# A change to a kernel

A Trainium2 kernel in Tile. Each change is traced through the code before it is run; then its result is given, and at the end why.

## The inputs

From the reference program:

~~~python
D_MODEL = 1024
BATCH = 1
SEQ = 256
DEPTH = 2
SSM_WIDTH = 512
SSM_GROUP = 16
SSM_GROUPS = SSM_WIDTH // SSM_GROUP
SSM_STATE = 64
LOG_DT_MIN = math.log(1e-3)
LOG_DT_MAX = math.log(1e-1)
ATTN_HEADS = 8
HEAD_DIM = 64
ATTN_WIDTH = ATTN_HEADS * HEAD_DIM
Q_BLOCK = 128
D_FF = 2816
FFN_RES = 0.5
N_SUB = 3
RMS_EPS = 1e-6
IN_WIDTH = SSM_WIDTH + 3 * ATTN_WIDTH + ATTN_HEADS + 2 * D_MODEL
kernel_name = "hybrid_s5_fox_macaron_adaln"
_drawn_inputs = setup_inputs
def setup_inputs(seed: int = 0) -> dict:
    key = jax.random.key(seed)
    ks = jax.random.split(key, 24)
    f32 = jnp.float32
    nrm = lambda k, shape, s: jax.random.normal(k, shape, f32) * s
    D, G, P, N = D_MODEL, SSM_GROUPS, SSM_STATE, SSM_GROUP
    a_im_init = jnp.pi * jnp.arange(P, dtype=f32)
    return {
        "x": nrm(ks[0], (BATCH, SEQ, D), 1.0),
        "c": nrm(ks[1], (BATCH, D), 1.0),
        "mod_w": nrm(ks[2], (DEPTH, D, N_SUB * 3 * D), 0.5 * D ** -0.5),
        "mod_b": nrm(ks[3], (DEPTH, N_SUB * 3 * D), 0.01),
        "norm_pre": 1.0 + nrm(ks[4], (DEPTH, N_SUB, D), 0.02),
        "norm_post": 1.0 + nrm(ks[5], (DEPTH, N_SUB, D), 0.02),
        "ffn_w_in": nrm(ks[6], (DEPTH, 2, D, 2 * D_FF), D ** -0.5),
        "ffn_w_out": nrm(ks[7], (DEPTH, 2, D_FF, D), D_FF ** -0.5),
        "mix_w_in": nrm(ks[8], (DEPTH, D, IN_WIDTH), D ** -0.5),
        "forget_b": 3.0 + nrm(ks[9], (DEPTH, ATTN_HEADS), 0.5),
        "ssm_a_re": -0.5 + nrm(ks[10], (DEPTH, G, P), 0.01),
        "ssm_a_im": a_im_init + nrm(ks[11], (DEPTH, G, P), 0.01),
        "ssm_log_dt": jax.random.uniform(ks[12], (DEPTH, G), f32, LOG_DT_MIN, LOG_DT_MAX),
        "ssm_b_re": nrm(ks[13], (DEPTH, G, P, N), (2 * N) ** -0.5),
        "ssm_b_im": nrm(ks[14], (DEPTH, G, P, N), (2 * N) ** -0.5),
        "ssm_c_re": nrm(ks[15], (DEPTH, G, N, P), (2 * P) ** -0.5),
        "ssm_c_im": nrm(ks[16], (DEPTH, G, N, P), (2 * P) ** -0.5),
        "ssm_d": nrm(ks[17], (DEPTH, SSM_WIDTH), 1.0),
        "glu_w": nrm(ks[18], (DEPTH, SSM_WIDTH, 2 * D), SSM_WIDTH ** -0.5),
        "attn_w_out": nrm(ks[19], (DEPTH, ATTN_WIDTH, D), ATTN_WIDTH ** -0.5),
        "mix_w_out": nrm(ks[20], (DEPTH, D, D), D ** -0.5),
    }
def setup_inputs(seed=0):
    import zlib
    import numpy as np
    out = dict(_drawn_inputs(seed))
    spreads = {}
    factors = {'mod_b': 2.841,
     'norm_pre': 4.477,
     'norm_post': 5.63,
     'ssm_a_re': 64.0,
     'ssm_a_im': 27.776,
     'ssm_log_dt': 30.368,
     'ssm_b_re': 38.92,
     'ssm_b_im': 39.496,
     'ssm_c_re': 37.52,
     'ssm_c_im': 38.72}
    for name, (base, spread) in spreads.items():
        noise = np.random.default_rng([zlib.crc32(name.encode()), seed]).standard_normal(out[name].shape)
        drawn = base * np.exp(spread * noise) if base else spread * noise
        out[name] = __import__('jax').numpy.asarray(drawn.astype(out[name].dtype))
    for name, factor in factors.items():
        out[name] = (out[name] * factor).astype(out[name].dtype)
    return out
~~~

## The kernel

This version passes the check below. Parts that the changes do not touch are left out, as marked.

~~~python
import numpy as np
import concourse.bacc as bacc
import concourse.bass as bass
import concourse.tile as tile
from concourse import bass_utils, mybir
F32 = mybir.dt.float32
F32R = mybir.dt.float32r
I32 = mybir.dt.int32
AF = mybir.ActivationFunctionType
ALU = mybir.AluOpType
AX = mybir.AxisListType
P = 128
D = 1024
SEQ = 256
NL = 2
# ... lines 16 to 19 left out
DH = 64
# ... lines 21 to 23 left out
MAGIC = 12582912.0
RAW = 8
SLOTS = 42
AHEAD = 4
HELD = 4
# ... lines 29 to 35 stand in the diff
    if s != 1:
        f = s // 2
        fi = lambda i: [("fi", l, f, i, j) for j in range(4)]
        fo = lambda i: [("fo", l, f, 2 * i), ("fo", l, f, 2 * i + 1)]
        if first:
# ... lines 41 to 45 left out
            for i in range(2, NU):
                out += fi(i)
                if i - 2 < NU - TAIL:
                    out += fo(i - 2)
        for i in range(NU - TAIL, NU):
# ... lines 51 to 61 stand in the diff
    return [("mod", l, s, r, b) for b in range(8)]
def stream_order():
    order = []
    first = [("mod", 0, 0, r, k) for k in range(8) for r in (1, 0)]
    order += first[0:4]
    for j in range(4):
        for i in range(4):
            order += [("fi", 0, 0, i, j)] + first[4 + 4 * j + i:5 + 4 * j + i]
    mods = [
# ... lines 71 to 77 left out
    mods[2] += vec(1, 2, 1) + vec(1, 2, 0)
    for g in range(6):
        l, s = divmod(g, 3)
        w = sub_weights(l, s, g == 0)
        m = mods[g]
        lo, hi = SPREAD[0 if g == 0 else 1 + s % 2]
        hi += len(w)
        at = [lo + (hi - lo) * i // len(m) for i in range(len(m))]
        n = 0
        for i, key in enumerate(w):
            while n < len(m) and at[n] <= i:
                order.append(m[n])
                n += 1
            order.append(key)
        assert n == len(m)
    return order
# ... lines 94 to 107 left out
        self.plan, self.gen, self.rank, self.done = plan, gen, rank, False
        plan.tasks.append(self)
        self.at = 0.0
# ... lines 111 to 122 left out
class Plan:
# ... lines 124 to 129 left out
    def ready(self, deps, eng=None):
        at = lambda t, e: 0.0 if e == eng else t
# ... lines 132 to 155 left out
            self.times[x.tensor.name] = t + (2.0 if eng == "dma" else self.LATENCY), eng
# ... lines 157 to 162 left out
    def pick(self, until):
        now = self.clk["pe"]
        best, soon = None, {}
        for t in sorted(self.tasks, key=lambda t: t.rank):
            eng, at = t.request()
            if eng in (None, "pe"):
                continue
            at = max(at, self.clk[eng])
# ... lines 171 to 174 left out
            at = max(at, now)
            if at <= until and (best is None or at < best[0]):
                best = at, t
        return best and best[1]
    def pace(self):
        while not self.busy:
            t = self.pick(self.clk["pe"])
            if t is None:
                return
            self.run(t)
    def advance(self, cond):
        while not cond():
            t = self.pick(1e9)
            assert t is not None
            self.run(t)
    def finish(self, task):
        while not task.done:
            if task.eng == "pe":
                self.clk["pe"] = max(self.clk["pe"], task.at)
                self.run(task)
            else:
                self.advance(lambda: task.done or task.eng == "pe")
    def tick(self):
        for t in list(self.tasks):
            eng, at = t.request()
            if eng == "pe" and at <= self.clk["pe"] + 0.2:
                self.run(t)
class Part:
    def __init__(self, plan, request, run, rank):
        self.request, self.run, self.get_rank = request, run, rank
        plan.tasks.append(self)
    rank = property(lambda self: self.get_rank())
class Stream:
# ... lines 208 to 214 stand in the diff
        ahead = lambda: 1 if len(self.fresh) < AHEAD else 4
        Part(self.plan, self.hi_at, self.hi, ahead)
        Part(self.plan, self.lo_at, self.lo, ahead)
# ... lines 218 to 224 stand in the diff
            kb.nc.sync.dma_start(t, self.ws[self.dma])
# ... lines 226 to 233 stand in the diff
        key, t = self.raw.pop(0)
        hi = self.kb.r4("hi", F32R)
        self.kb.nc.scalar.activation(hi, t, AF.Copy)
        self.split.append((key, t, hi))
        self.pump()
    def lo_at(self):
        return ("dve", self.plan.ready([self.split[0][2]])) if self.split else (None, 0.0)
    def lo(self):
        key, t, hi = self.split.pop(0)
        lo = self.kb.r4("lo", F32R)
        self.kb.nc.vector.tensor_tensor(lo, t, hi, op=ALU.subtract)
        self.live[key] = hi, lo
        self.fresh.add(key)
        self.over.append(self.plan.clk["dve"])
    def mod_at(self):
        return ("dve", self.plan.ready([self.mods[0][1]])) if self.mods else (None, 0.0)
    def mod_rank(self):
        if self.mods and self.mods[0][0][1:3] == (0, 0) and self.mods[0][0][3] < 2:
            return 0
        return self.hurry if self.hurry is not None else 1 if len(self.mods) >= HELD else 3
    def mod(self):
        self.kb.mod_piece(*self.mods.pop(0))
        self.over.append(self.plan.clk["dve"])
        self.pump()
    def need(self, key):
        if key not in self.live:
            self.plan.advance(lambda: key in self.live)
        self.fresh.discard(key)
# ... lines 262 to 267 stand in the diff
        self.vector = Timed(plan, "dve", nc.vector)
        self.scalar = Timed(plan, "act", nc.scalar)
        self.gpsimd = Timed(plan, "pool", nc.gpsimd)
        self.sync = Timed(plan, "dma", nc.sync)
        self.raw = nc
class Kern:
# ... lines 274 to 280 stand in the diff
        self.n += 1
        return self.r4p.tile(list(shape), dtype, tag="r4", name=f"{name}_{self.n}")
    def sm(self, name, w=16):
        self.n += 1
        return self.smp.tile([P, 16], F32, tag="sm", name=f"{name}_{self.n}")[:, 0:w]
    def psum(self, name):
        self.n += 1
        return self.psp.tile([P, D], F32, tag="ps", name=f"{name}_{self.n}")
    def task(self, gen, rank=0):
        return Task(self.plan, gen, rank)
    def finish(self, task):
        self.plan.finish(task)
    def tick(self):
        self.plan.tick()
    def mm3(self, out, lh, ll, rh, rl, first, last):
        mm = self.nc.tensor.matmul
        mm(out, lh, rh, start=first, stop=False)
        mm(out, lh, rl, start=False, stop=False)
        mm(out, ll, rh, start=False, stop=last)
    def mod_piece(self, key, t):
# ... lines 301 to 305 left out
        v.scalar_tensor_tensor(t, t, 1.0, self.crow, op0=ALU.mult, op1=ALU.mult, accum_out=col[:, b:b + 1])
        if i < 2:
            if r == 0:
                self.task(self.first_block(b))
# ... lines 310 to 313 left out
        self.vecs.add(i)
# ... lines 315 to 317 left out
    def mod_finish(self, l, s, r, bs):
        v = self.nc.vector
        i, n = 9 * l + 3 * s + r, 3 * l + s
        at = lambda t, k: t[:, 8 * k + bs.start:8 * k + bs.stop]
        col = at(self.mc, i)
        v.tensor_tensor(col, col, at(self.mb, i), op=ALU.add)
# ... lines 324 to 331 left out
        ps = self.psum("gT")
# ... lines 333 to 338 left out
        self.st.hurry = 0
        self.plan.advance(lambda: i in self.rows)
        self.finish(self.rows[i])
        self.st.hurry = None
# ... lines 343 to 364 left out
        nc.vector.tensor_tensor(t, y, rows[0], op=ALU.mult)
# ... lines 366 to 386 left out
        self.xr[m, k] = self.plan.clk["dve"] + self.plan.LATENCY
    def pre_split(self, m, xn, l, s):
        nc = self.nc
        pt = self.psum("xt")
# ... lines 391 to 395 left out
        for k in range(8):
            sl = slice(k * P, k * P + P)
            nc.scalar.activation(self.xh[:, m, k, :], pt[:, sl], AF.Identity, bias=self.mc[:, c + k:c + k + 1])
            hi.append(self.plan.clk["act"] + self.plan.LATENCY)
        def split():
            for k in range(8):
                yield "dve", hi[k]
                sl = slice(k * P, k * P + P)
                nc.vector.scalar_tensor_tensor(self.xl[:, m, k, :], pt[:, sl], self.mc[:, c + k:c + k + 1],
                                               self.xh[:, m, k, :], op0=ALU.add, op1=ALU.subtract)
                self.x_done(m, k)
        self.task(split())
    def first_block(self, k):
# ... lines 409 to 415 left out
        nc.scalar.activation(self.xh[:, :, k, :], src, AF.Identity, bias=b, scale=a)
        nc.scalar.activation(f, src, AF.Identity, bias=b, scale=a)
        yield "dve", self.plan.clk["act"] + self.plan.LATENCY
        nc.vector.tensor_tensor(self.xl[:, :, k, :], f, self.xh[:, :, k, :], op=ALU.subtract)
        for m in range(2):
            self.x_done(m, k)
    def transpose_split(self, m, src):
        nc = self.nc
        pt = self.psum("mt")
        for k in range(8):
            self.xr.pop((m, k), None)
            nc.tensor.transpose(pt[:, k * P:(k + 1) * P], src[k // 4][:, (k % 4) * P:(k % 4) * P + P], self.ident)
        def split():
            for b in range(2):
                s = slice(512 * b, 512 * b + 512)
# ... lines 431 to 439 stand in the diff
    def ffn_in(self, units):
        l, f = self.l, self.s // 2
        pss = {i: self.psum(f"f{i}") for i in units}
        for j in range(4):
            for i in units:
                ps = pss[i]
                key = ("fi", l, f, i, j)
                wh, wl = self.st.need(key)
# ... lines 448 to 454 left out
                if j == 3:
                    self.ht[i] = self.task(self.ffn_act(i, pss.pop(i)))
                self.st.done(key)
    def ffn_act(self, i, ps):
        nc = self.nc
        yield "act", ps
        sg = self.r4("sg")[:, 0:512]
        nc.scalar.activation(sg, ps[:, 0:512], AF.Silu)
        yield "dve", sg
        nc.vector.tensor_tensor(sg, sg, ps[:, 512:1024], op=ALU.mult)
        ht = self.r4("ht", F32R)
        yield "act", sg
        nc.scalar.activation(ht[:, 0:512], sg, AF.Copy)
        yield "dve", ht
        nc.vector.tensor_tensor(ht[:, 512:1024], sg, ht[:, 0:512], op=ALU.subtract)
        self.ht[i] = ht
    def unit(self, i):
        if isinstance(self.ht[i], Task):
            self.finish(self.ht[i])
        return self.ht[i]
    def ffn_nat(self, i, m, hook=None):
        nc = self.nc
        mm = nc.tensor.matmul
        if m == 0:
            self.fps[i] = [self.psum(f"n{i}"), self.r4("hn"), None]
        ps, h, _ = self.fps[i]
# ... lines 481 to 502 left out
    def ffn_turn(self, i, m):
        nc = self.nc
        ps, h, t = self.fps[i]
# ... lines 506 to 512 left out
        def split():
# ... lines 514 to 522 left out
    def out_piece(self, y, lh, ll, w, first, last):
        mm = self.nc.tensor.matmul
        wh, wl = w
        for n in range(2):
            mm(y[:, 512 * n:512 * n + 512], lh, wh[:, 512 * n:512 * n + 512], start=first, stop=False)
        for n in range(2):
            mm(y[:, 512 * n:512 * n + 512], lh, wl[:, 512 * n:512 * n + 512], start=False, stop=False)
        for n in range(2):
            mm(y[:, 512 * n:512 * n + 512], ll, wh[:, 512 * n:512 * n + 512], start=False, stop=last)
    def ffn_out(self, i, ms):
        l, f = self.l, self.s // 2
        ht = self.unit(i)
        for c in range(2):
            key = ("fo", l, f, 2 * i + c)
            w = self.st.need(key)
            if c == 1 and len(ms) == 2:
                self.tick()
            for m in ms:
                a = c * 256 + m * P
                self.out_piece(self.y[m], ht[:, a:a + P], ht[:, 512 + a:512 + a + P], w,
                               i == 0 and c == 0, i == NU - 1 and c == 1)
            if ms[-1] == 1:
                self.st.done(key)
        if ms[-1] == 1:
            del self.ht[i]
    def ffn_begin(self, hook):
        self.fps, self.ht = {}, {}
        self.ffn_nat(0, 0)
        self.ffn_nat(1, 0, hook)
    def ffn_outs(self, i):
        if i == 0:
            self.y = [self.psum("y0"), self.psum("y1")]
        self.ffn_out(i, [0, 1])
    def ffn_body(self):
        self.ffn_turn(0, 0)
        self.ffn_nat(0, 1)
        self.tick()
        self.ffn_turn(1, 0)
        self.ffn_nat(1, 1)
        self.ffn_turn(0, 1)
        self.tick()
        for i in range(2, NU):
            self.ffn_in([i])
# ... lines 566 to 572 stand in the diff
            if i == NU - 4:
                self.st.hurry = 1
            self.tick()
    def ffn_first(self):
# ... lines 577 to 579 left out
        self.task(self.forget_w(), 2)
        self.tables = self.task(self.s5_tables(0), 2)
        for i in range(4, NU):
            self.ffn_outs(i - 4)
            self.ffn_in([i])
            if i == NU - 5:
                self.st.hurry = 1
            self.tick()
    def ffn_tail(self, m, hook=None):
        for i in range(NU - TAIL, NU):
            self.ffn_out(i, [m])
            if hook and i > NU - TAIL:
                hook(i == NU - 1)
    def proj_nat(self, out, c, m, hook=None):
        for j in range(4):
            key = ("mi", self.l, c, j)
            wh, wl = self.st.need(key)
            for kk in range(2):
# ... lines 598 to 600 left out
                mm = self.nc.tensor.matmul
                mm(out, lh, wh[:, w], start=k == 0, stop=False)
                mm(out, lh, wl[:, w], start=False, stop=False)
                mm(out, ll, wh[:, w], start=False, stop=k == 7)
            if m == 1:
                self.st.done(key)
            if hook:
                hook(j == 3)
    def proj_both(self, ps, c, hook=None):
        mm = self.nc.tensor.matmul
        for j in range(4):
            key = ("mi", self.l, c, j)
            wh, wl = self.st.need(key)
            for m in range(2):
                out = ps[:, 512 * m:512 * m + 512]
                for kk in range(2):
                    k = 2 * j + kk
                    w = slice(512 * kk, 512 * kk + 512)
                    lh, ll = self.x_parts(m, k)
                    mm(out, lh, wh[:, w], start=k == 0, stop=False)
                    mm(out, lh, wl[:, w], start=False, stop=False)
                    mm(out, ll, wh[:, w], start=False, stop=k == 7)
# ... lines 623 to 629 stand in the diff
            for kk in range(2):
                k = 2 * j + kk
                rh, rl = self.x_parts(None, k)
                for t in range(4):
# ... lines 634 to 647 stand in the diff
        self.mix_vg(0, hook)
    def gates(self, c, tiles, hook=None):
# ... lines 650 to 656 stand in the diff
        self.nc.sync.dma_start(t, self.scr[key])
        return t
    def mix_body(self):
        nc, l = self.nc, self.l
        mm = nc.tensor.matmul
        tri, ones = self.tri, self.ones
        self.mix_vg(1)
        self.tick()
        wf = self.consts[f"wf{l}"]
        pf = self.psum("f")
        for k in range(8):
            sl = slice(8 * k, 8 * k + 8)
# ... lines 669 to 788 stand in the diff
            for k in range(4):
                key = ("ao", l, k)
                w = self.st.need(key)
                a = k * 256 + m * P
# ... lines 793 to 822 stand in the diff
        self.y[m] = self.psum(f"ym{m}")
        for k in range(8):
            key = ("mo", self.l, k)
            w = self.st.need(key)
            self.out_piece(self.y[m], *self.x_parts(m, k), w, k == 0, k == 7)
            if m == 0 and k == 3:
                self.finish(self.merged)
                self.transpose_split(1, [t[:, 512:1024] for t in self.sga])
                self.sga = self.sgb = None
            if m == 1:
                self.st.done(key)
            if hook and k > 2:
                hook(k == 7)
    def log_sigmoid(self, ps):
# ... lines 837 to 839 left out
        v.tensor_tensor(x.rearrange("p (m h) -> p m h", m=2), ps[:, 0:16].rearrange("p (m h) -> p m h", m=2),
                        self.consts["fb"][:, None, 8 * self.l:8 * self.l + 8].to_broadcast([P, 2, 8]), op=ALU.add)
        v.scalar_tensor_tensor(a, x, -1.0, x, op0=ALU.mult, op1=ALU.max)
        nc.scalar.activation(e, a, AF.Exp, scale=-1.0)
        v.tensor_scalar(s, e, 2.0, None, op0=ALU.add)
        v.reciprocal(s, s)
        v.tensor_tensor(s, s, e, op=ALU.mult)
        v.tensor_tensor(z, s, s, op=ALU.mult)
        v.tensor_scalar(p, z, 1.0 / 15, None, op0=ALU.mult)
        for d in (13, 11, 9, 7, 5, 3):
            v.scalar_tensor_tensor(p, p, 1.0 / d, z, op0=ALU.add, op1=ALU.mult)
        v.scalar_tensor_tensor(p, p, 1.0, s, op0=ALU.add, op1=ALU.mult)
        v.tensor_scalar(x, x, 0.0, None, op0=ALU.min)
        v.scalar_tensor_tensor(x, p, -2.0, x, op0=ALU.mult, op1=ALU.add)
        return x
    def mask_nb(self):
        tt = self.nc.vector.tensor_tensor
        d0, p, d1 = (t.rearrange("p (h s) -> p h s", h=H) for t in self.nb)
        mask = self.mask[:, None, :].to_broadcast([P, H, P])
        tt(d0, p, mask, op=ALU.add)
        tt(d1, d1, mask, op=ALU.add)
    def scan(self, vr, vi, cs, out):
        nc = self.nc
        l = self.l
        c, s = cs
        v = nc.vector
        r = self.r4("r")
        rv = r.rearrange("p (j c) -> p j c", j=16)
        nc.gpsimd.tensor_copy(rv, self.sr4[:, l, :, None].to_broadcast([P, 16, 64]))
        nc.gpsimd.memset(rv[:, :, 0:1], 0.0)
        zr, zi, t, t2 = self.r4("zr"), self.r4("zi"), self.r4("t"), self.r4("t2")
        for o, a, b, op in ((zr, c, vr, ALU.mult), (t2, s, vr, ALU.mult), (t, s, vi, ALU.mult), (zi, c, vi, ALU.mult),
                            (zr, zr, t, ALU.add), (zi, zi, t2, ALU.subtract), (t, r, zr, None), (t2, r, zi, None),
                            (zr, c, t, ALU.mult), (zi, s, t2, ALU.mult), (zr, zr, zi, ALU.subtract),
                            (t2, c, t2, ALU.mult), (t, s, t, ALU.mult), (t2, t2, t, ALU.add)):
            yield "dve", a, b
            if op is None:
                v.tensor_tensor_scan(o, a, b, 0.0, op0=ALU.mult, op1=ALU.add)
            else:
                v.tensor_tensor(o, a, b, op=op)
        out += [zr, t2]
    def gelu(self, ys, out):
        nc = self.nc
        yg = self.r4("yg")
        psv = ys.rearrange("p (a b c) -> p a b c", a=4, b=4)
# ... lines 885 to 891 left out
        ygh, ygl = self.r4("ygh", F32R), self.r4("ygl", F32R)
        nc.scalar.activation(ygh, yg, AF.Copy)
        yield "dve", ygh
        nc.vector.tensor_tensor(ygl, yg, ygh, op=ALU.subtract)
        out += [ygh, ygl]
    def scores(self, jt, qt, kt):
        mm = self.nc.tensor.matmul
        ps = self.psum("sc")
        for h in range(2):
            s = slice(64 * h, 64 * h + 64)
            mm(ps[:, 512 * h:512 * h + 128], qt[s, 256 * jt:256 * jt + 128], kt[s, 256 * jt:256 * jt + 128],
               start=True, stop=True)
            mm(ps[:, 512 * h + 128:512 * h + 384], qt[s, 256 * jt + 128:256 * jt + 256], kt[s, 256 * jt:256 * jt + 256],
               start=True, stop=True)
        lg = self.r4("lg")
        return ps, lg, self.task(self.softmax(jt, ps, lg))
    def softmax(self, jt, ps, lg):
        nc = self.nc
        st = self.sm("st")
# ... lines 911 to 936 left out
    def probs_t(self, sc):
        nc = self.nc
        ps, lg, softmax = sc
        self.finish(softmax)
        for h in range(2):
            for b in range(3):
                o = slice(512 * h + 128 * b, 512 * h + 128 * b + 128)
                nc.tensor.transpose(ps[:, o], lg[:, o], self.ident)
        v2 = lambda t: t.rearrange("p (h s) -> p h s", h=2)[:, :, 0:384]
        nc.scalar.activation(v2(lg), v2(ps), AF.Copy)
    def values(self, jt, sc):
        nc = self.nc
        mm = nc.tensor.matmul
        ps, pt, _ = sc
        for h in range(2):
            hd = 2 * jt + h
            p = slice(64 * h, 64 * h + 64)
            b = 512 * h
            v0 = self.v[:, 64 * hd:64 * hd + 64]
            v1 = self.v[:, 512 + 64 * hd:512 + 64 * hd + 64]
            mm(ps[p, 384:512], v0, pt[:, b:b + 128], start=True, stop=True)
            mm(ps[p, 896:1024], v0, pt[:, b + 128:b + 256], start=True, stop=False)
            mm(ps[p, 896:1024], v1, pt[:, b + 256:b + 384], start=False, stop=True)
        src = ps.rearrange("p (m t) -> p m t", m=2)[:, :, 384:512]
        oh, ol = (t[:, 256 * jt:256 * jt + 256].rearrange("p (m t) -> p m t", m=2) for t in self.at)
        nc.scalar.activation(oh, src, AF.Copy)
        nc.vector.tensor_tensor(ol, src, oh, op=ALU.subtract)
    def s5_scalars(self):
# ... lines 965 to 968 left out
        used = [0]
# ... lines 970 to 976 left out
        are, aim, ldt = (self.s5p[:, i, :] for i in range(3))
# ... lines 978 to 1134 left out
    def spill(self, key, t, cols=slice(0, D)):
# ... lines 1136 to 1204 left out
    def s5_cq(self, l, qd):
        self.cd = []
        for c in range(2):
# ... lines 1208 to 1212 left out
            self.cd.append(d)
        for c, d in enumerate(self.cd):
            o = self.scr[("c", l, c, qd // 2)].rearrange("p (j x) -> p j x", j=8)[:, 4 * (qd % 2):4 * (qd % 2) + 4, :]
            self.nc.sync.dma_start(o, d[:, :, 1:5].rearrange("p j s g n -> p j (s g n)"))
    def s5_d(self, l, qd, kt):
        nc = self.nc
        mm = nc.tensor.matmul
        yield "pe", *self.cd
        ps = self.psum("D")
        for j in range(4):
            jj = 4 * qd + j
            for c in range(2):
                lhs = self.bd[c][jj // 8][:, P * (jj % 8) + 96:P * (jj % 8) + 128]
                mm(ps[32 * j:32 * j + 32, 0:P], lhs, self.cd[c][:, j, 0:4].rearrange("p s g n -> p (s g n)"),
                   start=c == 0, stop=c == 1)
        k = kt[:, P * qd:P * qd + P]
        nc.scalar.activation(k, ps[:, 0:P], AF.Copy)
        yield "dve", kt
        nc.vector.scalar_tensor_tensor(k[:, 0:32], self.consts["i32"], self.consts["dsk"][:, 4 * l + qd:4 * l + qd + 1],
                                       k[:, 0:32], op0=ALU.mult, op1=ALU.add)
    def s5_place(self, l, kt):
        k = kt.rearrange("p (q x) -> p q x", q=4)
        d = self.scr["d"][:, 16 * l:16 * l + 16, :].rearrange("p (q j) x -> p q j x", q=4)
# ... lines 1236 to 1238 left out
    def s5_tables(self, l):
        if l == 0:
            z = self.r4("zero")
            self.nc.gpsimd.memset(z[:, 0:96], 0.0)
            for s in range(1, 4):
# ... lines 1244 to 1251 stand in the diff
        kt = self.r4("kt")[:, 0:512]
        for q in range(4):
# ... lines 1254 to 1259 stand in the diff
        pool = tc.tile_pool
        with (tc.manual_schedule(engines=ENG), pool(name="cst", bufs=1) as cst, pool(name="r4p", bufs=SLOTS) as self.r4p,
              pool(name="smp", bufs=16) as self.smp,
              pool(name="psp", bufs=4, space=bass.MemoryType.PSUM) as self.psp):
            self.x = [cst.tile([P, D], F32, name=f"x{m}") for m in range(2)]
            self.xh = cst.tile([P, 2, 8, P], F32R, name="xh")
            self.xl = cst.tile([P, 2, 8, P], F32R, name="xl")
            self.crow = cst.tile([P, D], F32, name="crow")
            self.ident = cst.tile([P, P], F32, name="ident")
# ... lines 1269 to 1284 left out
            nc.sync.dma_start(self.ident, I["cm"][:, 3, :])
            nc.sync.dma_start(self.crow, I["c"].to_broadcast([P, D]))
            self.st = Stream(self, I["ws"], self.order)
            self.st.pump(2)
            nc.sync.dma_start(cols, I["cols"])
            self.st.pump()
# ... lines 1291 to 1296 left out
            for l in range(2):
                for h in range(2):
                    for c in range(2):
                        self.scr[("bt", l, c, h)] = tc.dram_tile([P, D], F32, name=f"sbt{l}{c}{h}")
                        self.scr[("c", l, c, h)] = tc.dram_tile([P, D], F32, name=f"sc{l}{c}{h}")
                    self.scr[("w", l, h)] = tc.dram_tile([P, D], F32, name=f"sw{l}{h}")
                self.scr[("nb", l)] = tc.dram_tile([16, P], F32, name=f"snb{l}")
                for r in range(3):
                    i = 9 * l + 3 * r + 2
                    self.scr[("g", i)] = tc.dram_tile([8 if i == 17 else 24, P], F32, name=f"sg{i}")
# ... lines 1307 to 1310 left out
            for m in range(2):
                r = self.rstd(self.sumsq(self.x[m], xn[m], "ssx"))
                nc.vector.tensor_scalar(xn[m], self.x[m], r, None, op0=ALU.mult)
                ps = self.psum("xnt")
                for k in range(8):
                    nc.tensor.transpose(ps[:, k * P:k * P + P], xn[m][:, k * P:k * P + P], self.ident)
# ... lines 1317 to 1320 left out
            nc.vector.tensor_scalar(cols[:, 144:240], cols[:, 144:240], ROOT, None, op0=ALU.mult)
# ... lines 1322 to 1325 left out
            def forget_w():
# ... lines 1327 to 1329 left out
                nc.scalar.activation(wfh, wf, AF.Copy)
                yield "dve", wfh
                nc.vector.tensor_tensor(wfl, wf, wfh, op=ALU.subtract)
# ... lines 1333 to 1335 left out
            xn = [None, None]
            for g in range(6):
                self.l, self.s = l, s = divmod(g, 3)
                nxt = divmod(g + 1, 3) if g < 5 else None
# ... lines 1340 to 1353 stand in the diff
                tail(1, self.hook(chain, lambda: self.pre_split(0, xn[0], *nxt)) if nxt else None)
                chain = self.task(self.chain(1, self.y[1], rows, xn[1]))
                self.y = rows = None
            self.finish(chain)
    def hook(self, task, go):
        state = [False]
        def call(last):
            if state[0]:
                return
            if not last and not (task.done and task.at <= self.plan.clk["pe"]):
                return
            self.finish(task)
            go()
            state[0] = True
        return call
def piece(a, key):
    kind, l = key[0], key[1]
    if kind == "mod":
        _, _, s, r, k = key
        v = 3 * s + r
        return a["mod_w"][l, :, D * v + P * k:D * v + P * k + P].T
    if kind == "fi":
        _, _, f, i, j = key
        w = a["ffn_w_in"][l, f, 256 * j:256 * j + 256].reshape(2, P, 2, FF)[:, :, :, 256 * i:256 * i + 256]
        return w.transpose(1, 0, 2, 3).reshape(P, D)
# ... lines 1379 to 1381 left out
    if kind == "mi":
        _, _, c, j = key
        w = a["mix_w_in"][l, 256 * j:256 * j + 256, CHUNK[c]:CHUNK[c] + 512].reshape(2, P, 512)
        return w.transpose(1, 0, 2).reshape(P, D)
    if kind == "gl":
# ... lines 1387 to 1392 left out
def layout(a, order):
    f32 = np.float32
    ws = np.empty((len(order), P, D), f32)
    for i, key in enumerate(order):
# ... lines 1397 to 1411 left out
    bt = lambda t: t.reshape(NL, 16, P, 16).transpose(0, 2, 1, 3).reshape(NL, P, 256)
    ct = lambda t: bt(np.ascontiguousarray(t.transpose(0, 1, 3, 2)))
# ... lines 1414 to 1419 left out
def kernel(**inputs):
    a = {k: np.asarray(v) for k, v in inputs.items()}
    order = stream_order()
    ins = layout(a, order)
    nc = bacc.Bacc("TRN2", target_bir_lowering=False, num_devices=1)
    I = {k: nc.dram_tensor(k, list(v.shape), F32, kind="ExternalInput").ap() for k, v in ins.items()}
# ... lines 1426 to 1432 left out
~~~

## The check

Each version is built for the chip and then run in the instruction-level simulator with its race detector on. The run must end, and the outputs must be finite and agree with the reference within bounds. A version can fail by a data race, a semaphore race, a deadlock, NaN or inf, wrong values, a read of memory that it has not written, or a refusal by the build. The simulator fills memory that was never written with NaN and refuses most reads of bytes that still belong to an earlier tile. Tile gives a tile its slot at its first write; tiles of one tag take their slots in the order in which the code first writes them, while other ready work may be reordered; a deadlock over slots is found when the kernel is built.

## Change 1, to the kernel above

~~~diff
--- before.py
+++ after.py
@@ -29,7 +29,8 @@
 DEEP = 10
 SPREAD = ((0, -10), (8, -18), (6, -10))
 HOLD = 0.6
-LIMITS = (12, 9)
+KEPT = {"ffn": 10, "mix0": 8, "mix1": 20, "mix2": 20, "mix3": 16, "mix4": 11}
+TABLES = (6, 13)
 ENG = {mybir.EngineType.PE, mybir.EngineType.DVE, mybir.EngineType.Activation, mybir.EngineType.SP, mybir.EngineType.Pool}
 CHUNK = {"u": 0, "q": 512, "k": 1024, "v": 1536, "ga0": 2056, "ga1": 2568, "gb0": 3080, "gb1": 3592}
 def sub_weights(l, s, first=False):
@@ -51,11 +52,11 @@
             out += fo(i)
         return out
     out = []
-    for c in ("v", "ga0", "u", "q", "k", "ga1", "gb0", "gb1"):
+    for c in ("v", "ga0", "q", "k", "u", "ga1", "gb0", "gb1"):
         out += [("mi", l, c, j) for j in range(4)]
+    out += [("ao", l, k) for k in range(4)]
     for n in range(2):
         out += [("gl", l, n, k) for k in range(4)]
-    out += [("ao", l, k) for k in range(4)]
     out += [("mo", l, k) for k in range(8)]
     return out
 def vec(l, s, r):
@@ -208,7 +209,7 @@
     def __init__(self, kb, ws, order):
         self.kb, self.ws, self.order, self.plan = kb, ws, order, kb.plan
         self.dma = 0
-        self.limit = LIMITS[0]
+        self.kept = KEPT["ffn"]
         self.hurry, self.over = None, []
         self.raw, self.mods, self.split = [], [], []
         self.live, self.fresh = {}, set()
@@ -218,7 +219,7 @@
         Part(self.plan, self.mod_at, self.mod, self.mod_rank)
     def pump(self, most=None):
         kb, most = self.kb, most or RAW
-        while self.dma < len(self.order) and len(self.raw) + len(self.mods) < most:
+        while self.dma < len(self.order) and len(self.raw) + len(self.mods) < most and self.used() < self.room():
             key = self.order[self.dma]
             t = kb.r4(f"raw{self.dma}")
             self.plan.floor = self.over[-DEEP] if len(self.over) >= DEEP else 0.0
@@ -226,8 +227,12 @@
             self.plan.floor = None
             (self.mods if key[0] == "mod" else self.raw).append((key, t))
             self.dma += 1
+    def used(self):
+        return len(self.raw) + len(self.mods) + 2 * (len(self.live) + len(self.split))
+    def room(self):
+        return SLOTS - self.kept - (TABLES[self.kb.stage] if self.kb.stage is not None else 0)
     def hi_at(self):
-        if not self.raw or len(self.live) + len(self.split) >= self.limit:
+        if not self.raw or self.used() >= self.room() and len(self.fresh) + len(self.split) > 1:
             return None, 0.0
         return "act", self.plan.ready([self.raw[0][1]])
     def hi(self):
@@ -262,6 +267,7 @@
         return self.live[key]
     def done(self, key):
         del self.live[key]
+        self.pump()
 class Engines:
     def __init__(self, plan, nc):
         self.tensor = Timed(plan, "pe", nc.tensor)
@@ -274,7 +280,7 @@
     def __init__(self, tc, I, out, order):
         self.plan = Plan()
         self.tc, self.nc, self.I, self.out = tc, Engines(self.plan, tc.nc), I, out
-        self.rows, self.vecs, self.xr = {}, {0, 1}, {}
+        self.rows, self.vecs, self.xr, self.stage = {}, {0, 1}, {}, None
         self.order = order
         self.n = 0
     def r4(self, name, dtype=F32, shape=(P, D)):
@@ -431,9 +437,9 @@
                 oh = self.xh[:, m, 4 * b:4 * b + 4, :].rearrange("p k t -> p (k t)")
                 ol = self.xl[:, m, 4 * b:4 * b + 4, :].rearrange("p k t -> p (k t)")
                 yield "act", pt
-                nc.scalar.activation(oh, pt[:, s], AF.Copy)
+                nc.scalar.activation(oh, pt[:, s], AF.Copy, scale=0.5)
                 yield "dve", self.plan.clk["act"] + self.plan.LATENCY
-                nc.vector.tensor_tensor(ol, pt[:, s], oh, op=ALU.subtract)
+                nc.vector.scalar_tensor_tensor(ol, pt[:, s], 0.5, oh, op0=ALU.mult, op1=ALU.subtract)
                 for k in range(4 * b, 4 * b + 4):
                     self.x_done(m, k)
         self.task(split())
@@ -566,7 +572,6 @@
             if i == 2:
                 self.ffn_turn(1, 1)
                 if self.s == 0:
-                    self.st.limit = LIMITS[1]
                     self.tables = self.task(self.s5_tables(1), 2)
             if i - 2 < NU - TAIL:
                 self.ffn_outs(i - 2)
@@ -623,7 +628,7 @@
             self.st.done(key)
             if hook:
                 hook(j)
-    def proj_t(self, ps, c):
+    def proj_t(self, ps, c, hook=None):
         for j in range(4):
             key = ("mi", self.l, c, j)
             wh, wl = self.st.need(key)
@@ -634,14 +639,17 @@
                     w = slice(kk * 512 + t * P, kk * 512 + t * P + P)
                     self.mm3(ps[:, t * 256:t * 256 + 256], wh[:, w], wl[:, w], rh, rl, k == 0 and t % 2 == 0, k == 7 and t % 2 == 1)
             self.st.done(key)
+            if hook:
+                hook(j)
     def mix_vg(self, m, hook=None):
         nc = self.nc
         ps = self.psum("vg")
         self.proj_nat(ps[:, 0:512], "v", m)
         nc.scalar.activation(self.v[:, 512 * m:512 * m + 512], ps[:, 0:512], AF.Copy)
         self.proj_nat(ps[:, 512:1024], "ga0", m, hook)
-        nc.scalar.activation(self.sga[0][:, 512 * m:512 * m + 512], ps[:, 512:1024], AF.Sigmoid)
+        nc.scalar.activation(self.sga[0][:, 512 * m:512 * m + 512], ps[:, 512:1024], AF.Tanh, scale=0.5)
     def mix_begin(self, hook):
+        self.st.kept = KEPT["mix0"]
         self.v = self.r4("v")
         self.sga = [self.r4("sga0")]
         self.sgb = []
@@ -650,7 +658,7 @@
         ps = self.psum(c)
         self.proj_both(ps, c, hook)
         t = self.r4(c)
-        self.nc.scalar.activation(t, ps, AF.Sigmoid)
+        self.nc.scalar.activation(t, ps, AF.Tanh, scale=0.5)
         tiles.append(t)
     def scratch_in(self, name, key):
         t = self.r4(name)
@@ -669,120 +677,82 @@
             self.mm3(pf[0:8, 0:256], wf[0][:, sl], wf[1][:, sl], *self.x_parts(None, k), k == 0, k == 7)
         ft = self.r4("ft")
         nc.vector.tensor_copy(ft[0:8, 0:256], pf[0:8, 0:256])
-        ps = self.psum("u")
-        self.proj_t(ps, "u")
-        u = self.r4("U")
-        psv = ps.rearrange("p (a c t) -> p a c t", a=4, t=4)
-        uv = u.rearrange("p (a b c) -> p a b c", a=4, b=4)
-        def spread():
-            for t in range(4):
-                for b in range(4):
-                    o, i = uv[32 * t:32 * t + 32, :, b, :], psv[32 * b:32 * b + 32, :, :, t]
-                    if b < 3:
-                        yield "act", ps
-                        nc.scalar.activation(o, i, AF.Copy)
-                    else:
-                        yield "dve", ps
-                        nc.vector.tensor_copy(o, i)
-        spread = self.task(spread())
+        ps = self.psum("q")
+        self.proj_t(ps, "q")
+        qt = self.r4("qt")
+        nc.scalar.activation(qt, ps, AF.Copy, scale=DH ** -0.5)
         self.tick()
         for m in range(2):
             nc.tensor.transpose(pf[:, 512 + 8 * m:520 + 8 * m], ft[0:8, P * m:P * m + P], self.ident[0:8, 0:8])
         lf = self.log_sigmoid(pf[:, 512:528])
-        self.finish(self.tables)
-        bt = [[self.scratch_in("bt", ("bt", l, c, h)) for h in range(2)] for c in range(2)]
-        dt = [self.r4("d") for h in range(2)]
-        for h in range(2):
-            nc.sync.dma_start(dt[h].rearrange("p (j x) -> p j x", j=8), self.scr["d"][:, 16 * l + 8 * h:16 * l + 8 * h + 8, :])
-        ps = self.psum("q")
-        self.proj_t(ps, "q")
-        qt = self.r4("qt")
-        nc.scalar.activation(qt, ps, AF.Copy, scale=DH ** -0.5)
+        ps = self.psum("k")
+        self.proj_t(ps, "k")
+        kt = self.r4("kt")
+        nc.scalar.activation(kt, ps, AF.Copy)
         ps = self.psum("cum")
         mm(ps[:, 0:8], tri, lf[:, 0:8], start=True, stop=True)
         mm(ps[:, 8:16], tri, lf[:, 8:16], start=True, stop=False)
         mm(ps[:, 8:16], ones, lf[:, 0:8], start=False, stop=True)
         self.cq = self.sm("cq")
         nc.vector.tensor_copy(self.cq, ps[:, 0:16])
+        self.tick()
+        self.st.kept = KEPT["mix1"]
+        pu = self.psum("u")
+        self.proj_t(pu, "u", lambda j: j == 0 and self.forget_rows(ps))
+        ps = None
+        u = self.r4("U")
+        spread = self.task(self.spread(pu, u))
+        self.finish(self.tables)
+        bt = [[self.scratch_in("bt", ("bt", l, c, h)) for h in range(2)] for c in range(2)]
+        dt = [self.r4("d") for h in range(2)]
+        for h in range(2):
+            nc.sync.dma_start(dt[h].rearrange("p (j x) -> p j x", j=8), self.scr["d"][:, 16 * l + 8 * h:16 * l + 8 * h + 8, :])
+        cs = [self.scratch_in("w", ("w", l, c)) for c in range(2)]
+        self.mask_nb()
+        sc = self.scores(0, qt, kt)
+        self.at = self.r4("ath", F32R), self.r4("atl", F32R)
+        self.gates("ga1", self.sga)
         self.finish(spread)
-        cs = [self.scratch_in("w", ("w", l, c)) for c in range(2)]
-        vr, vi = self.psum("vr"), self.psum("vi")
-        for j in range(16):
-            for c, o in ((0, vr), (1, vi)):
-                mm(o[:, 64 * j:64 * j + 64], bt[c][j // 8][:, P * (j % 8):P * (j % 8) + P],
-                   u[:, 64 * j:64 * j + 64], start=True, stop=True)
-        nc.tensor.transpose(ps[0:16, 512:640], self.cq, self.ident)
-        ct = self.r4("cumt")
-        nc.vector.tensor_scalar(ct[0:16, 0:P], ps[0:16, 512:640], -1.0, None, op0=ALU.mult)
-        row = self.scr[("nb", l)]
-        nc.sync.dma_start(row, ct[0:16, 0:P])
+        self.probs_t(sc)
         ys = self.psum("ys")
         sl = lambda j: slice(P * (j % 8), P * (j % 8) + P)
         for j in range(16):
             mm(ys[:, 64 * j:64 * j + 64], dt[j // 8][:, sl(j)], u[:, 64 * j:64 * j + 64], start=j % 8 == 0, stop=False)
+        self.values(0, sc)
+        sc = self.scores(1, qt, kt)
+        vr, vi = self.psum("vr"), self.psum("vi")
+        for j in range(16):
+            for c, o in ((0, vr), (1, vi)):
+                mm(o[:, 64 * j:64 * j + 64], bt[c][j // 8][:, sl(j)], u[:, 64 * j:64 * j + 64], start=True, stop=True)
         bt = dt = u = None
         s = []
-        scan = self.task(self.scan(vr, vi, cs, s), 1)
+        scan = self.task(self.scan(vr, vi, cs, s), 0.5)
         vr = vi = cs = None
-        ps = self.psum("k")
-        self.proj_t(ps, "k")
-        kt = self.r4("kt")
-        nc.scalar.activation(kt, ps, AF.Copy)
-        flat = row.rearrange("(m h) s -> m (h s)", m=2)
-        self.nb = [self.r4(n) for n in ("nbd0", "nbp", "nbd1")]
-        nc.sync.dma_start(self.nb[1], flat[0:1, :].to_broadcast([P, D]))
-        nc.sync.dma_start(self.nb[2], flat[1:2, :].to_broadcast([P, D]))
+        self.probs_t(sc)
+        self.values(1, sc)
         ct = [[self.scratch_in("c", ("c", l, c, h)) for h in range(2)] for c in range(2)]
-        self.gates("ga1", self.sga)
+        self.st.kept = KEPT["mix2"]
+        self.gates("gb0", self.sgb)
+        sc = self.scores(2, qt, kt)
+        self.gates("gb1", self.sgb)
+        self.probs_t(sc)
+        nxt = self.scores(3, qt, kt)
         self.finish(scan)
         sr, si = s
         for j in range(16):
             o = ys[:, 64 * j + 1:64 * j + 64]
             mm(o, ct[0][j // 8][:, sl(j)], sr[:, 64 * j:64 * j + 63], start=False, stop=False)
             mm(o, ct[1][j // 8][:, sl(j)], si[:, 64 * j:64 * j + 63], start=False, stop=j % 8 == 7)
+            if j == 7:
+                self.values(2, sc)
         sr = si = ct = s = None
-        self.mask_nb()
-        sc = self.scores(0, qt, kt)
+        self.st.kept = KEPT["mix3"]
+        self.probs_t(nxt)
         yg = []
         gelu = self.task(self.gelu(ys, yg), 0.5)
         ys = None
-        self.at = self.r4("ath", F32R), self.r4("atl", F32R)
-        self.gates("gb0", self.sgb)
-        self.tick()
-        self.probs_t(sc)
-        nxt = self.scores(1, qt, kt)
-        self.gates("gb1", self.sgb, lambda j: j == 0 and self.values(0, sc))
-        sc = nxt
-        self.probs_t(sc)
-        nxt = self.scores(2, qt, kt)
-        self.finish(gelu)
-        ygh, ygl = yg
-        for n in range(2):
-            z = [self.psum("z0"), self.psum("z1")]
-            for k in range(4):
-                key = ("gl", l, n, k)
-                w = self.st.need(key)
-                for m in range(2):
-                    a = k * 256 + m * P
-                    self.out_piece(z[m], ygh[:, a:a + P], ygl[:, a:a + P], w, k == 0, k == 3)
-                if n == 0 and k == 0:
-                    self.values(1, sc)
-                    sc = nxt
-                if n == 1 and k == 1:
-                    self.probs_t(sc)
-                if n == 1 and k == 2:
-                    self.values(3, sc)
-                    sc = None
-                self.st.done(key)
-            if n == 0:
-                self.probs_t(sc)
-            self.glu = self.task(self.glu_out(n, z))
-            z = None
-            if n == 0:
-                nxt = self.scores(3, qt, kt)
-                self.values(2, sc)
-                sc = nxt
-            self.tick()
+        self.values(3, nxt)
+        sc = nxt = None
         merges = []
         for m in range(2):
             yb = self.psum("yb")
@@ -793,30 +763,69 @@
                 self.out_piece(yb, self.at[0][:, a:a + P], self.at[1][:, a:a + P], w, k == 0, k == 3)
                 if m == 1:
                     self.st.done(key)
-            merges.append(self.task(self.merge(m, yb)))
+            merges.append(self.task(self.gate_b(m, yb), 0.5))
             yb = None
-            self.tick()
-        self.finish(merges[0])
+        self.finish(gelu)
+        self.at = self.nb = self.v = None
+        self.st.kept = KEPT["mix4"]
+        for n, ms in ((0, (0, 1)), (1, (0,)), (1, (1,))):
+            z = {m: self.psum("z") for m in ms}
+            for k in range(4):
+                key = ("gl", l, n, k)
+                w = self.st.need(key)
+                for m in ms:
+                    a = k * 256 + m * P
+                    self.out_piece(z[m], yg[0][:, a:a + P], yg[1][:, a:a + P], w, k == 0, k == 3)
+                if ms[-1] == 1:
+                    self.st.done(key)
+            for m in ms:
+                self.finish(merges[m])
+            merges[ms[-1]] = self.task(self.merge(n, z))
+            z = None
+            if ms[-1] == 1:
+                self.tick()
         self.transpose_split(0, [t[:, 0:512] for t in self.sga])
         self.merged = merges[1]
-        self.at = self.nb = self.v = None
-    def glu_out(self, n, z):
-        nc = self.nc
-        for m in range(2):
-            yield "act", z[m]
-            sg = self.r4("sgz")[:, 0:512]
-            sa = self.sga[n][:, 512 * m:512 * m + 512]
-            nc.scalar.activation(sg, z[m][:, 512:1024], AF.Sigmoid)
-            yield "dve", sg
-            nc.vector.tensor_tensor(sa, sa, sg, op=ALU.mult)
-            nc.vector.tensor_tensor(sa, sa, z[m][:, 0:512], op=ALU.mult)
-    def merge(self, m, yb):
-        nc = self.nc
+    def spread(self, ps, u):
+        nc = self.nc
+        psv = ps.rearrange("p (a c t) -> p a c t", a=4, t=4)
+        uv = u.rearrange("p (a b c) -> p a b c", a=4, b=4)
+        for t in range(4):
+            for b in range(4):
+                o, i = uv[32 * t:32 * t + 32, :, b, :], psv[32 * b:32 * b + 32, :, :, t]
+                if b < 3:
+                    yield "act", ps
+                    nc.scalar.activation(o, i, AF.Copy)
+                else:
+                    yield "dve", ps
+                    nc.vector.tensor_copy(o, i)
+    def forget_rows(self, ps):
+        nc = self.nc
+        nc.tensor.transpose(ps[0:16, 512:640], self.cq, self.ident)
+        ct = self.r4("cumt")
+        nc.vector.tensor_scalar(ct[0:16, 0:P], ps[0:16, 512:640], -1.0, None, op0=ALU.mult)
+        row = self.scr[("nb", self.l)]
+        nc.sync.dma_start(row, ct[0:16, 0:P])
+        flat = row.rearrange("(m h) s -> m (h s)", m=2)
+        self.nb = [self.r4(n) for n in ("nbd0", "nbp", "nbd1")]
+        nc.sync.dma_start(self.nb[1], flat[0:1, :].to_broadcast([P, D]))
+        nc.sync.dma_start(self.nb[2], flat[1:2, :].to_broadcast([P, D]))
+    def gate_b(self, m, yb):
         for n in range(2):
             yield "dve", yb
-            sa, sb = (t[n][:, 512 * m:512 * m + 512] for t in (self.sga, self.sgb))
-            nc.vector.tensor_tensor(sb, sb, yb[:, 512 * n:512 * n + 512], op=ALU.mult)
-            nc.vector.tensor_tensor(sa, sa, sb, op=ALU.add)
+            sb = self.sgb[n][:, 512 * m:512 * m + 512]
+            self.nc.vector.scalar_tensor_tensor(sb, sb, 1.0, yb[:, 512 * n:512 * n + 512], op0=ALU.add, op1=ALU.mult)
+    def merge(self, n, z):
+        nc = self.nc
+        for m, ps in z.items():
+            yield "act", ps
+            t = self.r4("tz")[:, 0:512]
+            sa, sb = (g[n][:, 512 * m:512 * m + 512] for g in (self.sga, self.sgb))
+            nc.scalar.activation(t, ps[:, 512:1024], AF.Tanh, scale=0.5)
+            yield "dve", t
+            nc.vector.scalar_tensor_tensor(t, t, 1.0, ps[:, 0:512], op0=ALU.add, op1=ALU.mult)
+            nc.vector.scalar_tensor_tensor(sa, sa, 1.0, t, op0=ALU.add, op1=ALU.mult)
+            nc.vector.scalar_tensor_tensor(sa, sa, 0.5, sb, op0=ALU.mult, op1=ALU.add)
     def mix_tail(self, m, hook=None):
         if m == 0:
             self.y = [None, None]
@@ -1244,8 +1253,10 @@
                 self.nc.sync.dma_start(self.scr["d"][32 * s:32 * s + 32, :, 0:32 * s],
                                        z[32 * s:32 * s + 32, None, 0:32 * s].to_broadcast([32, 32, 32 * s]))
             yield from self.s5_scalars()
+        self.stage = 0
         self.s5_load(l)
         yield from self.s5_w(l)
+        self.stage = 1
         yield from self.s5_b(l)
         yield from self.s5_bt(l)
         yield from self.s5_c(l)
@@ -1254,6 +1265,7 @@
             yield from self.s5_cq(l, q)
             yield from self.s5_d(l, q, kt)
         self.s5_place(l, kt)
+        self.stage = None
         self.bd = self.cd = self.cp = self.bc = None
     def run(self):
         tc, nc, I = self.tc, self.nc, self.I
@@ -1340,14 +1352,12 @@
                 begin, body, tail = ((self.ffn_begin, self.ffn_body if g else self.ffn_first, self.ffn_tail) if s != 1 else
                                      (self.mix_begin, self.mix_body, self.mix_tail))
                 if g:
-                    self.st.limit = LIMITS[s == 1]
                     begin(self.hook(chain, lambda: self.pre_split(1, xn[1], l, s)))
                 body()
-                if s == 0:
-                    self.st.limit = LIMITS[1]
                 if s == 0 and l == 1:
                     self.finish(self.tables)
                 rows = self.load_rows()
+                self.st.kept = KEPT["ffn"]
                 tail(0)
                 xn = [self.r4(f"xn{m}") for m in range(2)]
                 chain = self.task(self.chain(0, self.y[0], rows, xn[0]))
~~~

### Trace

1. The diff, hunk by hunk.
 - `LIMITS` goes; `KEPT` and `TABLES` appear.
 - `sub_weights`: `u` moves behind `k`, `ao` ahead of `gl`.
 - `Stream`: `limit` becomes `kept`; `pump` and `hi_at` are bounded by `used()` against `room()`; `done` now pumps (tag `r4`, 42 slots).
 - `Kern` gains `stage`; `s5_tables` sets it to 0, 1, None.
 - `transpose_split` scales by 0.5 into `xh`/`xl`.
 - `proj_t` gains a hook; sigmoids become `Tanh, scale=0.5`.
 - `mix_body` is reordered (tags `ps`, four slots of two banks, and `r4`); `spread` and `forget_rows` become methods; `glu_out`/`merge` become `gate_b`/`merge`.
 - `run` drops the limits and sets `kept` before `tail(0)`.

2. Names. `Stream` reads `self.kb.stage`, and `Kern.__init__` sets it to None before `run` builds the stream. `used()` reads `live` and `split`, set in `__init__` before the first `pump(2)`. Every printed use of `LIMITS` and `st.limit` is removed. Lines 577 to 579 are left out, so no claim is made about them.

3. Arithmetic. sigmoid(x) = (1 + tanh(x/2))/2. `gate_b` gives `sb = (tb+1)*yb`, twice the wanted term. `merge` gives `t = (tz+1)*z`, twice; `sa = (sa+1)*t`, four times; then `sa*0.5 + sb`, twice the sum. `transpose_split` multiplies by 0.5 in both parts: `oh` is the rounded half and `ol = 0.5*pt - oh`. The printed callers of `transpose_split` are both in the mix. The scale closes exactly.

4. Operands. The Trainium skill's PSUM page allows a VectorE instruction one PSUM tensor input. `gate_b` takes `sb` (SBUF) and `yb`; `merge` takes `t` (SBUF) and `ps`; `transpose_split` takes `pt` and `oh` (SBUF). Each has one. Outputs are 4-byte and in SBUF. Start partitions are 0 throughout, so the two-SBUF-input quadrant hazard is absent.

5. Stream order against consumption. Consumed: v, ga0 (for m=0 and again m=1), q, k, u, ga1, gb0, gb1, ao, gl n=0, gl n=1, mo. The list is `v ga0 q k u ga1 gb0 gb1`, then `ao`, `gl`, `mo`. They match, so when a needed key is absent from `live`, `fresh` is empty.

6. Can `need` starve? With `fresh` empty, `hi_at` lets one raw through even at `used() >= room()`, because `len(fresh)+len(split) > 1` is false. Raw must be nonempty, so `pump` must have had room beside the held keys. `mix_begin` holds 8 keys, 16 slots: room is 42-8=34, or 21 with tables at stage 1. `ao` holds 4 keys against 42-16=26. `gl` n=1 holds 4 against 31; `mo` holds 8 keys, 16, against 32. Under `mix1` with tables unfinished room is 9, but `u` is released key by key and `done` pumps. Mods alone number at most 8, and each `mod` pumps again. For the feed-forward tail `TAIL` is left out; the old limit of 9 keys at `s == 0` bounded the held ones by 9, so 18 against 42-10-13=19. No starvation there.

7. PSUM slots, by accesses still to come. `cum` and `pu` during `u`, with `forget_rows` writing `cum` columns 512:640 before it dies: 2. `pu`, sc0, ga1: 3. After `finish(spread)`: sc0, `ys`. `values(0)` ends sc0; sc1, `ys`, `vr`, `vi`: 4. `values(1)` ends sc1; gb0, `ys`, `vr`, `vi`: 4. sc2 takes gb0's place: 4. gb1 would be a fifth if `vr`/`vi` were still unread; the first four operations of `scan` read them and need only `cs` and its own tiles. `scan` has rank 0.5 and runs beside gb0's 48 matmuls, and nothing in those four operations waits on gb1. Closed. Later: `ys`, sc2, sc3 is 3; yb0 and yb1 with `ys` is 3; `finish(gelu)` ends `ys` before z0, z1 make 4 with the two yb; gate_b is finished before n=1, whose two z with z0, z1 make 4; `finish(merges[1])` ends z0, z1 before `mt`. Never more than four without a free-running reader.

8. SBUF slots in `mix1`. `v`, sga 2, `qt`, `kt`, nb 3, `at` 2, `u`, bt 4, dt 2, cs 2, lg 1 make 20, which is `KEPT["mix1"]`. With 22 streamed tiles that is 42.

9. SBUF slots around the scan. `v`, sga 2, `qt`, `kt`, nb 3, `at` 2 make 10; cs 2 and `r zr zi t t2` make 17; `ct` 4 makes 21; sgb0 22; lg of scores(2) 23. Against 22 streamed tiles that is up to 45. Does this deadlock? A blocked tile holds back later first writes of the tag and, since the kernel runs under `tc.manual_schedule(engines=ENG)`, everything written after its first write on that engine. If the scan's tiles came first, the scan runs on and drops `r`, `zi`, `t` and cs. If a `ct` load came first and holds the scan back, the PE can still run gb0, whose four keys are already split when the stream is that full (8 raw leave 7 live); that gives 8 slots, enough for `ct`, then the scan. gb1's PSUM follows. The shortage delays prefetch but closes no cycle in either order. After the scan: 10 + `zr`,`t2` + ct 4 + sgb 2 + lg 2 = 20, as `KEPT["mix2"]` says.

10. A stream filled under room 34 when `mix1` lowers it to 22? Pumping stops until `done` brings it down; `u` and `ga1` free 16. An early `lg` in that window waits for ga1's keys, which need no later `r4` tile. The same reasoning closes it.

11. Moved reads. `forget_rows` runs after `self.cq` is copied and writes `ct` and `row` before the two loads; `mask_nb` comes after `proj_t(pu, ...)`, so `nb` exists. `finish(self.tables)` precedes every read of `bt`, `d`, `w`, `c`. `self.at` is made before `values(0)`. `sc` for `values(2)` at `j == 7` has passed `probs_t`. `ys` accumulates with `start=False` in its own banks, so other tiles' starts do not clear its bits.

12. `finish(merges[0])` is gone ahead of `transpose_split(0, ...)`. After trip two `merges[0]` is `merge(1, {0})`, which writes `sga[1][:,0:512]`; trip three finishes only `merges[1]`, which is `merge(0, ...)`. If the task were still unissued, the transposes would read the raw tanh. Trip three issues 4 × 6 = 24 matmuls of 512 columns, about 5 us at the warm rate. The task needs one 512-column tanh and one DVE step of three operations. Default rank 0 beats `hi`, `lo` and mods in `pick`, and `merge(0)` had trip two's 24 matmuls for itself. DVE can be ahead of the PE by about one step, so the last step starts by roughly 4 us. `Timed` is left out, but `pace` issues work up to the PE clock. The plan's schedule very likely issues it in time, though by timing rather than by a stated wait.

13. Weighing. Values, operands, stream order and PSUM counts close; slot overcommit resolves through keys already split. The riskiest access is the transposes' read of `sga[1][:,0:512]`, covered by trip three's length and by rank 0 in `pick`; a miss would give wrong values. Second is a slot deadlock at the scan, closed by gb0's keys. A pass is forecast.

Verdict before the run: it passes the check (chance of passing: 73 in 100).

### Result

The version passed the check.

## Why change 1 passed

A near version deadlocked:

~~~text
DeadlockException: Deadlock detected!
Tile cd_474_3330 (needed by I-3331, InstActivation from kernel.py::100) is waiting for a slot of tag 'r4' of pool 'r4p' (bufs=42); all of that tag's slots are held by U_453_3224, bc_202_1579, bd_393_2844, bd_395_2860, bd_400_2891, bd_409_2942, cd_473_3325, cpi_461_3262, cpr_460_3261, hi_411_2958, hi_414_2979, hi_417_2996, hi_421_3027, hi_434_3097, hi_437_3117, hi_445_3159, hi_449_3193, hi_463_3272, kt_425_3058, kt_465_3278, lo_424_3046, lo_432_3083, lo_433_3093, lo_436_3110, lo_444_3150, lo_447_3166, lo_451_3198, lo_452_3211, lo_469_3301, nbd1_442_3126, nbp_441_3125, qt_401_2896, raw151_427_30 [cut]
[cut]
~~~

From that version to this one (the hunks that bear on the fault; 7 others are left out):

~~~diff
--- before.py
+++ after.py
@@ -30,5 +30,6 @@
 SPREAD = ((0, -10), (8, -18), (6, -10))
 HOLD = 0.6
-LIMITS = (12, 9)
+KEPT = {"ffn": 10, "mix0": 8, "mix1": 20, "mix2": 20, "mix3": 16, "mix4": 11}
+TABLES = (6, 13)
 ENG = {mybir.EngineType.PE, mybir.EngineType.DVE, mybir.EngineType.Activation, mybir.EngineType.SP, mybir.EngineType.Pool}
 CHUNK = {"u": 0, "q": 512, "k": 1024, "v": 1536, "ga0": 2056, "ga1": 2568, "gb0": 3080, "gb1": 3592}
@@ -219,5 +220,5 @@
     def pump(self, most=None):
         kb, most = self.kb, most or RAW
-        while self.dma < len(self.order) and len(self.raw) + len(self.mods) < most:
+        while self.dma < len(self.order) and len(self.raw) + len(self.mods) < most and self.used() < self.room():
             key = self.order[self.dma]
             t = kb.r4(f"raw{self.dma}")
@@ -227,6 +228,10 @@
             (self.mods if key[0] == "mod" else self.raw).append((key, t))
             self.dma += 1
+    def used(self):
+        return len(self.raw) + len(self.mods) + 2 * (len(self.live) + len(self.split))
+    def room(self):
+        return SLOTS - self.kept - (TABLES[self.kb.stage] if self.kb.stage is not None else 0)
     def hi_at(self):
-        if not self.raw or len(self.live) + len(self.split) >= self.limit:
+        if not self.raw or self.used() >= self.room() and len(self.fresh) + len(self.split) > 1:
             return None, 0.0
         return "act", self.plan.ready([self.raw[0][1]])
@@ -275,5 +281,5 @@
         self.plan = Plan()
         self.tc, self.nc, self.I, self.out = tc, Engines(self.plan, tc.nc), I, out
-        self.rows, self.vecs, self.xr = {}, {0, 1}, {}
+        self.rows, self.vecs, self.xr, self.stage = {}, {0, 1}, {}, None
         self.order = order
         self.n = 0
@@ -645,4 +650,5 @@
         nc.scalar.activation(self.sga[0][:, 512 * m:512 * m + 512], ps[:, 512:1024], AF.Tanh, scale=0.5)
     def mix_begin(self, hook):
+        self.st.kept = KEPT["mix0"]
         self.v = self.r4("v")
         self.sga = [self.r4("sga0")]
@@ -691,4 +697,5 @@
         nc.vector.tensor_copy(self.cq, ps[:, 0:16])
         self.tick()
+        self.st.kept = KEPT["mix1"]
         pu = self.psum("u")
         self.proj_t(pu, "u", lambda j: j == 0 and self.forget_rows(ps))
@@ -1244,6 +1254,8 @@
                                        z[32 * s:32 * s + 32, None, 0:32 * s].to_broadcast([32, 32, 32 * s]))
             yield from self.s5_scalars()
+        self.stage = 0
         self.s5_load(l)
         yield from self.s5_w(l)
+        self.stage = 1
         yield from self.s5_b(l)
         yield from self.s5_bt(l)
@@ -1254,4 +1266,5 @@
             yield from self.s5_d(l, q, kt)
         self.s5_place(l, kt)
+        self.stage = None
         self.bd = self.cd = self.cp = self.bc = None
     def run(self):
~~~

The rule is in the check: a slot deadlock over a tag is found at build. The place to count is `self.finish(self.tables)`, which now follows `qt`, `kt` and `forget_rows`. The kernel before the change finished the tables right after `u`. Mix tiles there were `v`, `sga0`, `U`: 3 + 13 (`TABLES[1]`) + 18 (nine pairs, `LIMITS[1]`) + 8 raw = 42 slots. The reorder adds `qt`, `kt`, `nbp`, `nbd1`: 46.

The near version has the reorder with the old cap. Its printed holders include nine `hi`, nine `lo`, nine table tiles (`bc`, four `bd`, `cd`, `cpi`, `cpr`, `kt_465`) and `U`, `qt`, `kt_425`, `nbp`, `nbd1`: 32. Eight raws, `v` and `sga0` would make 42; the list is cut, so that part is likely. Another `cd` then finds no slot. Likely the pairs wait for matmuls that the code places after the tables' own, so nothing frees.

`used()` against `room()` counts raws, pairs and the tables' share together. With `stage` 1 the room is 42 - 8 - 13 = 21 under `mix0` and 42 - 20 - 13 = 9 under `mix1`. Even a stream still at 21 fits: 7 mix + 13 + 21 = 41.

On a chip. No chip run of this version is shown, and a pass in the simulator leaves that open.

The trace in hindsight. The forecast was right. Step 6 came nearest to the deciding point, naming room 9 under `mix1` with tables unfinished, but used it only to ask about starvation. Steps 8 to 10 summed the slots after the tables or with room 34 falling to 22; the peak with table tiles beside `qt`, `kt`, `U` and the `nb` rows (7 + 13 + stream) was never added up, and that is where the near version stopped. Step 12 leaned on `Timed`, which is left out, and on `pick`, whose lines are partly left out, for the missing `finish(merges[0])`; the pass settles that doubt for this build in the simulator only. Step 9's overcommit of 45 is likewise shown not to block the build.

To carry over. When a reorder moves the point where a background task is finished, add that task's peak tiles to every tile now live before that point and to the prefetch stream's cap, all in the shared tag. A cap that counts keys rather than slots must be recounted with raws and pairs.
